# A change to a kernel

A Trainium2 kernel in raw Bass. Each change is traced through the code before it is run; then its result is given, and at the end why.

## The inputs

From the reference program:

~~~python
D_MODEL = 1024
BATCH = 1
SEQ = 256
DEPTH = 1
RET_HEADS = 8
RET_DK = 64
RET_DV = 128
RET_CHUNK = 128
ROPE_BASE = 10000.0
SB_HEADS = 8
SB_DH = 64
SB_BLOCK = 128
PEER_HEADS = 8
N_KEYS = 128
N_EXPERTS = N_KEYS * N_KEYS
PEER_TOPK = 16
PEER_DKEY = 256
PEER_CHUNK = 128
EPS = 1e-6
RET_QK = RET_HEADS * RET_DK
RET_V = RET_HEADS * RET_DV
SB_W = SB_HEADS * SB_DH
IN_SIZES = (RET_QK, RET_QK, RET_V, RET_V, SB_W, SB_W, SB_W, D_MODEL, D_MODEL)
IN_WIDTH = sum(IN_SIZES)
DEPTH_2 = 2
CHUNK = 64
N_MIXERS = 2
N_A_LAYERS = (DEPTH_2 + 1) // 2
N_B_LAYERS = DEPTH_2 // 2
SGU_CHUNK = 2 * CHUNK
SGU_HALF = D_MODEL
SGU_GROUPS = 16
SGU_GROUP_DIM = SGU_HALF // SGU_GROUPS
RWKV_HEAD_DIM = 64
RWKV_HEADS = D_MODEL // RWKV_HEAD_DIM
DECAY_LORA = 64
AAA_LORA = 64
GATE_LORA = 160
GN_EPS = 64e-5
N_SHIFT_MIX = 6
FFN_DIM = 2816
CONV_WIDTH = 3
RMS_EPS = 1e-6
_drawn_inputs = setup_inputs
def setup_inputs(seed=0):
    out = dict(first_inputs(seed))
    for name, value in second_inputs(seed + 1).items():
        if name != "x":
            out[name + "_2"] = value
    return out
def setup_inputs(seed=0):
    import zlib
    import numpy as np
    out = dict(_drawn_inputs(seed))
    spreads = {}
    factors = {'ret_k_norm': 2.995,
     'ret_group_norm': 2.78,
     'sb_q_norm': 3.978,
     'sb_k_norm': 4.257,
     'sgu_b_in_2': 3.666,
     'sgu_g_v_2': 5.213,
     'rwkv_w1_2': 8.0,
     'rwkv_w2_2': 8.0,
     'rwkv_a0_2': 3.331,
     'rwkv_a1_2': 8.0,
     'rwkv_a2_2': 8.0,
     'rwkv_k_k_2': 3.266,
     'rwkv_ln_w_2': 3.01,
     'rwkv_ln_b_2': 7.784,
     'ffn_conv_b_2': 3.216}
    for name, (base, spread) in spreads.items():
        noise = np.random.default_rng([zlib.crc32(name.encode()), seed]).standard_normal(out[name].shape)
        drawn = base * np.exp(spread * noise) if base else spread * noise
        out[name] = __import__('jax').numpy.asarray(drawn.astype(out[name].dtype))
    for name, factor in factors.items():
        out[name] = (out[name] * factor).astype(out[name].dtype)
    return out
~~~

## The kernel

This version passes the check below. Parts that the changes do not touch are left out, as marked.

~~~python
import numpy as np
import concourse.bass as bass
from concourse import mybir
P = 128
D = 1024
KT = D // P
SEQ = 256
TC = SEQ // P
HEADS = 8
DK = 64
DV = 128
N_KEYS = 128
TOPK = 16
SLOTS = HEADS * TOPK
# ... lines 15 to 19 left out
EPS = 1e-6
GN_EPS = 64e-5
MASKED = -30000.0
# ... lines 23 to 28 stand in the diff
AX = mybir.AxisListType.X
RQ, RK, RV, SQ, SK, SV, RG, GA, GB = 0, 512, 1024, 2048, 2560, 3072, 3584, 4608, 5632
PROJ_W = 6656
CONST_PARTS = [("ident", 128), ("decay", HEADS * 256), ("cos", 64), ("sin", 64), ("stick_neg", 128),
# ... lines 33 to 35 left out
CONST_AT = {}
_at = 0
for _n, _w in CONST_PARTS:
    CONST_AT[_n] = (_at, _w)
    _at += _w
CONST_W = _at
# ... lines 42 to 47 left out
for _n, _w in PARAM_PARTS:
    PARAM_AT[_n] = _at
    _at += _w
# ... lines 51 to 56 stand in the diff
L_BSB = L_BRET + N_BRET
L_WOUT = L_BSB + N_BSB
L_WQ = L_WOUT + N_WOUT
L_PEER_END = L_WQ + N_WQ
L_SIN = L_PEER_END
L_WS = L_SIN + 4
L_SOUT = L_WS + 1
L_SGU_END = L_SOUT + 2
# ... lines 65 to 73 left out
        self.uses = [0] * 8
        self.at = {}
        self.next = 0
    def take(self, name):
        b = self.next
        self.next = (b + 1) % 8
        self.at[name] = (b, self.uses[b])
# ... lines 81 to 88 left out
    def sync(self):
        self.eng.wait_ge(self.sem, self.n)
# ... lines 91 to 93 left out
def build(nc, d_x, d_const, d_param, d_rows, d_ring, d_k12, d_u, d_v, d_up, d_down, d_brow, d_final, d_out, upto=99):
    plan = BankPlan()
    sems = {}
    def S(name):
        if name not in sems:
            sems[name] = nc.alloc_semaphore(name)
        return sems[name]
    base = (nc.sbuf_base + 31) // 32 * 32
    total = (nc.sbuf_base + nc.sbuf_bytes_remaining - base) // 4
    def view(name, at, shape, dt=F32):
        return nc.alloc_sbuf_tensor_at(name, [P] + list(shape), dt, offset=base + 4 * at)
    at = 0
# ... lines 106 to 113 left out
    const = keep("const", [CONST_W])
    param = keep("param", [PARAM_W])
    k12 = keep("k12", [2, 128])
    X = keep("X", [TC, D])
    XN = keep("XN", [TC, D])
# ... lines 119 to 124 stand in the diff
    at += 1536
    RING_AT = at
    ring = view("ring", RING_AT, [RING, SLOT_W])
    ARENA_AT = RING_AT + RING * SLOT_W
    BROW_W = 3072
    BROW_AT = total - BROW_W
    ARENA_W = BROW_AT - ARENA_AT
    DECAY_AT = CONST_AT["decay"][0]
    def C(name):
        a, w = CONST_AT[name]
        return const[:, a:a + w]
# ... lines 136 to 140 left out
    cos, sin = (C(n).rearrange("p (c f) -> p c f", c=TC) for n in ("cos", "sin"))
# ... lines 142 to 151 left out
    assert a <= total, (a, BROW_AT, ARENA_W, RING_AT, total)
    SP = view("SP", XN_AT, [4, 384])
    retT = view("retT", XT_AT, [HEADS, SEQ])
    mixT = view("mixT", XN_AT, [KT, SEQ])
    Y = proj[:, :, RQ:RQ + 1024]
    scr = proj[:, :, SQ:SQ + 1024]
# ... lines 158 to 169 stand in the diff
    top_i = view("top_i", a, [TC, 16, TOPK], U32)
    a += 512
    top_if = view("top_if", a, [TC, 16, TOPK])
    a += 512
    best = view("best", a, [TC, HEADS, TOPK])
    a += 256
    pos = view("pos", a, [TC, SLOTS], U32)
    a += 256
    pos12 = view("pos12", a, [2, TC, SLOTS], U32)
    a += 512
    pos12f = view("pos12f", a, [2, TC, SLOTS])
# ... lines 181 to 197 stand in the diff
    b_s = view("b_s", BROW_AT + 2048, [8, P])
    uT = view("uT", ARENA_AT, [KT, SEQ])
    vv = view("vv", ARENA_AT + 2048, [TC, D])
    yT = view("yT", ARENA_AT + 4096, [KT, SEQ])
    sq_junk = view("sq_junk", ARENA_AT + 6144, [TC, D])
# ... lines 203 to 227 left out
        view(n, kslot[i], [PAIRS, P]) for i, n in enumerate(("m_xd", "m_yd", "m_ex", "m_x2", "m_y2", "m_x4", "m_y4", "m_r")))
    ak, rb, rk_, btok, ktok = (
        view(n, w, [PAIRS, P]) for n, w in (("ak", XT_AT), ("rb", XT_AT + 1024), ("rk_", XN_AT), ("btok", XN_AT + 1024),
                                            ("ktok", ARENA_AT + 2048 * 5 + 1024)))
# ... lines 232 to 239 left out
    PS = [nc.alloc_psum_tensor(f"bank{b}", [P, 512], F32) for b in range(8)]
    filled = [S(f"bank{b}_filled") for b in range(8)]
    drained = [S(f"bank{b}_drained") for b in range(8)]
    ring_loaded = [S(f"ring{i}_loaded") for i in range(RING)]
    release = {}
    def wait_filled(eng, name):
        b, k = plan.at[name]
        eng.wait_ge(filled[b], k + 1)
        return PS[b]
    def wait_drained(eng, name):
        b, k = plan.at[name]
        eng.wait_ge(drained[b], k + 1)
    def drain(name, ins):
        ins.then_inc(drained[plan.at[name][0]], 1)
    def wait_x(eng, i):
        if i == 0:
            for c in range(TC):
                eng.wait_ge(S(f"x{c}_loaded"), 16)
# ... lines 258 to 265 left out
        else:
            eng.wait_ge(S("experts_added" if i == 2 else "ffn_added"), 4)
    def bc(ap, shape):
        return ap.to_broadcast([P] + list(shape))
    with nc.Block() as block:
        @block.tensor
        def _(pe):
# ... lines 273 to 405 left out
            for c in range(TC):
                for g in range(4):
                    o = fill(("ps", c, g))
                    for j in range(4):
# ... lines 410 to 469 stand in the diff
            pe.wait_ge(S("experts_added"), 4)
            for j in range(2):
                cols("su", L_SIN + j, j, XT)
            for j in range(2):
                rows("sv", L_SIN + 2 + j, j, XT)
# ... lines 475 to 490 left out
            def feed_forward(l):
                transposes_of_norm(3 + 2 * l)
                for b in range(8):
                    pe.wait_ge(drained[b], plan.uses[b])
# ... lines 495 to 497 left out
                def up(n, s, loaded, reuse):
                    if reuse is not None:
                        pe.wait_ge(S("up_used"), reuse)
                    pe.wait_ge(S(f"up{s}_loaded"), loaded)
# ... lines 502 to 508 left out
                def down(n, s, loaded, last=False):
                    pe.wait_ge(S("hT_ready"), n + 1 + base_)
                    pe.wait_ge(S(f"down{s}_loaded"), loaded)
# ... lines 512 to 690 left out
        def _(sp):
            def load(n):
# ... lines 693 to 696 left out
                sp.dma_start(ring[:, n % RING, :], d_ring[n]).then_inc(ring_loaded[n % RING], 16)
            for c in range(TC):
                sp.dma_start(X[:, c, :], d_x[c * P:(c + 1) * P, :]).then_inc(S(f"x{c}_loaded"), 16)
            sp.dma_start(const[:, :], d_const).then_inc(S("const_loaded"), 16)
            sp.dma_start(param[:, :], d_param).then_inc(S("param_loaded"), 16)
            sp.dma_start(qk_gain[:, :, :], d_rows).then_inc(S("gain_loaded"), 16)
            sp.dma_start(k12[:, :, :], d_k12).then_inc(S("k12_loaded"), 16)
# ... lines 704 to 736 stand in the diff
                        load(n)
            def feed_loads(l):
                def pair(n, s, free):
                    if free is not None:
                        sp.wait_ge(S("up_filled"), free)
                    sp.dma_start(ring[:, s, :], d_up[l][n]).then_inc(S(f"up{s}_loaded"), 16)
                    if free is not None:
                        sp.wait_ge(S("hT_used"), free)
                    sp.dma_start(ring[:, 2 + s, 0:2048], d_down[l][n]).then_inc(S(f"down{s}_loaded"), 16)
# ... lines 746 to 755 left out
            if upto >= 7:
                sp.wait_ge(S("up_filled"), FBLOCKS)
                sp.wait_ge(S("hT_used"), FBLOCKS)
                for n in range(L_R, L_END):
                    if n < L_R + RING:
                        sp.dma_start(ring[:, n % RING, :], d_ring[n]).then_inc(ring_loaded[n % RING], 16)
# ... lines 762 to 779 left out
            else:
                wait_x(sp, {1: 0, 2: 1, 3: 1, 4: 2, 5: 3, 6: 4, 7: 5}[upto])
                for c in range(TC):
                    sp.wait_ge(S(f"x{c}_loaded"), 16)
# ... lines 784 to 786 left out
        def _(act):
            A = nc.scalar.activation
            step = Steps(act, S("act_steps"))
            def norm_sums(i):
                wait_x(act, i)
                for c in range(TC):
                    A(XN[:, c, :], X[:, c, :], ACT.Square, accum_out=stat[:, 2 * i + c:2 * i + c + 1]).then_inc(S("norm_ss"), 1)
                act.wait_ge(S("norm_ms"), i + 1)
                A(stat[:, 16 + 2 * i:18 + 2 * i], stat[:, 16 + 2 * i:18 + 2 * i], ACT.Sqrt).then_inc(S("norm_sd"), 1)
            def norm_turned(i, gain):
                for b in (1, 3):
                    o = wait_filled(act, ("xt", i, b))
                    for m in range(2):
                        t = A(XT[:, 2 * b + m, :], o[:, m * SEQ:(m + 1) * SEQ], ACT.Copy, scale=col(gain, 2 * b + m))
                    drain(("xt", i, b), t)
            def copy(name, dst):
                o = wait_filled(act, name)
                drain(name, A(dst, o[:, :], ACT.Copy))
# ... lines 805 to 807 left out
            if upto >= 2:
                for s in range(4):
                    act.wait_ge(S("qk_ms"), s + 1)
                    A(stat[:, 128 + 16 * s:144 + 16 * s], stat[:, 128 + 16 * s:144 + 16 * s], ACT.Sqrt).then_inc(S("qk_sd"), 1)
            for j in range(7, 13):
                for c in range(TC):
                    o = wait_filled(act, ("proj", j, c))
                    drain(("proj", j, c), A(proj[:, c, j * 512:(j + 1) * 512], o[:, :], ACT.Silu if j < 9 else ACT.Sigmoid))
# ... lines 816 to 820 left out
            for h in range(HEADS):
                o = wait_filled(act, ("ry", h))
                drain(("ry", h), A(Y[:, :, h * DV:(h + 1) * DV], o[:, 0:256].rearrange("p (c e) -> p c e", c=TC), ACT.Copy))
            act.wait_ge(S("ret_ms"), 1)
            A(stat[:, 416:432], stat[:, 416:432], ACT.Sqrt).then_inc(S("ret_sd"), 1)
            for half in range(2):
                act.wait_ge(S("minus_abs_ready"), half + 1)
                step(A(SP[:, :, :], SP[:, :, :], ACT.Exp))
                A(SP[:, :, :], SP[:, :, :], ACT.Ln, bias=C("ones")[:, 0:1]).then_inc(S("ln_ready"), 1)
# ... lines 830 to 832 left out
                A(W[:, :, :], Z[:, :, :], ACT.Exp).then_inc(S("stick_w_ready"), 1)
            for b in (1, 3):
                o = wait_filled(act, ("rt", b))
                for m in range(2):
                    t = A(retT[:, 2 * b + m, :], o[:, m * SEQ:(m + 1) * SEQ], ACT.Copy, scale=col("ret_group_norm", 2 * b + m))
                drain(("rt", b), t)
            for b in (1, 3):
                copy(("mt", b), mixT[:, 2 * b:2 * b + 2, :])
            if upto < 3:
# ... lines 842 to 876 stand in the diff
            norm_turned(2, "norm_mix0")
            for b in range(4):
                o = wait_filled(act, ("su", b))
                for m in range(2):
                    t = A(uT[:, 2 * b + m, :], o[:, m * SEQ:(m + 1) * SEQ], ACT.Gelu, bias=col("b_u", 2 * b + m))
                drain(("su", b), t)
# ... lines 883 to 887 left out
            for c in range(TC):
                A(sq_junk[:, c, :], vv[:, c, :], ACT.Square, accum_out=stat[:, 432 + c:433 + c]).then_inc(S("vv_ss"), 1)
            act.wait_ge(S("vv_ms"), 1)
            A(stat[:, 434:436], stat[:, 434:436], ACT.Sqrt).then_inc(S("vv_sd"), 1)
            if upto < 6:
                return
            def feed_forward(l):
# ... lines 895 to 898 left out
                def block_(n, s, first):
# ... lines 900 to 902 left out
                    for j in range(4):
                        z = PS[2 * s + j // 2][:, (j % 2) * SEQ:(j % 2 + 1) * SEQ]
                        tap = lambda k: param[:, bass.ds(n * 16 + (at_ + 4 * j + k), 1)]
                        A(acc[:, s, j, :], z, ACT.Identity, scale=tap(2), bias=tap(3)).then_inc(S("tap2_ready"), 1)
                    act.wait_ge(S("gate_conv"), n + (base_ + 1))
                    A(gate[:, s, :, :], acc[:, s, 0:2, :], ACT.Silu).then_inc(S("silu_ready"), 1)
# ... lines 909 to 926 left out
            drain(("lw",), A(lora[0:64, 0, :], o[0:64, 0:SEQ], ACT.Tanh))
            o = wait_filled(act, ("la",))
            drain(("la",), A(lora[0:64, 1, :], o[0:64, 0:SEQ], ACT.Copy))
            o = wait_filled(act, ("lg",))
            A(lora[:, 2, :], o[:, 0:SEQ], ACT.Sigmoid)
            drain(("lg",), A(lora[0:32, 3, :], o[0:32, SEQ:2 * SEQ], ACT.Sigmoid))
            for name, dst, bias in (("w2", sgT, "w0"), ("a2", aaT, "a0")):
                for b in range(4):
# ... lines 935 to 937 left out
                    drain((name, b), t)
# ... lines 939 to 942 left out
            A(ssT[:, :, :], ssT[:, :, :], ACT.Sqrt).then_inc(S("kk_sd"), 1)
            act.wait_ge(S("cl_ready"), 1)
            A(decT[:, :, :], clT[:, :, :], ACT.Exp).then_inc(S("exp_ready"), 1)
            A(incT[:, :, :], clT[:, :, :], ACT.Exp, scale=-1.0).then_inc(S("exp_ready"), 1)
            act.wait_ge(S("cl_before_ready"), 1)
            A(sgT[:, :, :], sgT[:, :, :], ACT.Exp).then_inc(S("exp_ready"), 1)
# ... lines 949 to 967 left out
        def _(ve):
# ... lines 969 to 1036 left out
            for h in range(HEADS):
# ... lines 1038 to 1041 left out
                drain(("rs", h), V.tensor_tensor(PT[:, h % 2, SEQ:384], o[:, SEQ:384], decay[:, h, 0:P], ALU.mult))
# ... lines 1043 to 1053 left out
            V.tensor_scalar(stat[:, 416:432], stat[:, 400:416], 1.0 / DV, EPS, ALU.mult, ALU.add).then_inc(S("ret_ms"), 1)
# ... lines 1055 to 1061 left out
            for half in range(2):
                if half:
                    ve.wait_ge(S("stick_w_ready"), half)
                for h in range(4):
# ... lines 1066 to 1069 left out
                    drain(("zs", 4 * half + h), V.tensor_scalar(Z[:, h, P:2 * P], o[:, P:2 * P], DK ** -0.5, None, ALU.mult))
# ... lines 1071 to 1075 left out
                for h in range(4):
                    o = wait_filled(ve, ("cum", 4 * half + h))
                    drain(("cum", 4 * half + h), V.tensor_tensor(Z[:, h, :], Z[:, h, :], o[:, 0:384], ALU.subtract))
                wait_drained(ve, ("cum", 4 * half + 3))
                V.tensor_copy(stat[:, 480:481], C("ones")[:, 0:1]).then_inc(S("stick_log_ready"), 1)
                o = wait_filled(ve, ("sb", half))
                drain(("sb", half), V.tensor_copy(sbT[:, 2 * half:2 * half + 2, :], o[:, :].rearrange("p (m t) -> p m t", m=2)))
            for b in (0, 2):
# ... lines 1084 to 1086 left out
                drain(("rt", b), t)
# ... lines 1088 to 1090 left out
            for j in range(2):
                for c in range(TC):
                    o = wait_filled(ve, ("ya", j, c))
                    drain(("ya", j, c), V.tensor_tensor(Y[:, c, j * 512:(j + 1) * 512], o[:, :], proj[:, c, GA + j * 512:GA + (j + 1) * 512], ALU.mult))
            for j in range(2):
                for c in range(TC):
                    o = wait_filled(ve, ("yb", j, c))
                    t_ = tmp[:, c, j * 512:(j + 1) * 512]
                    drain(("yb", j, c), V.tensor_tensor(t_, o[:, :], proj[:, c, GB + j * 512:GB + (j + 1) * 512], ALU.mult))
# ... lines 1100 to 1103 left out
                copy(("mt", b), mixT[:, 2 * b:2 * b + 2, :].rearrange("p m t -> p (m t)"))
            add_to_x("wo")
            if upto < 3:
# ... lines 1107 to 1112 stand in the diff
                for m in range(n):
                    step.mark(V.max(val(m)[:, 0:8], src(m)))
                step.sync()
# ... lines 1116 to 1125 left out
                    step.mark(V.max_index(idx(m)[:, 8:16], val(m)[:, 8:16], src(m)))
                step.sync()
            for c in range(TC):
# ... lines 1129 to 1134 stand in the diff
                                     bc(v4[:, :, 1, :].unsqueeze(2), [HEADS, TOPK, TOPK]), ALU.add))
                flat = lambda h: cand[:, c, h, :, :].rearrange("p a b -> p (a b)")
                top16(HEADS, flat, lambda h: best[:, c, h, :], lambda h: pos[:, c, h * TOPK:(h + 1) * TOPK])
                step.mark(V.tensor_scalar(pos12[:, 0, c, :], pos[:, c, :], 4, None, ALU.logical_shift_right))
                step(V.tensor_scalar(pos12[:, 1, c, :], pos[:, c, :], TOPK - 1, None, ALU.bitwise_and))
                g4 = pick[:, 2, c, :].rearrange("p (h k) -> p h k", h=HEADS)
                V.tensor_tensor(g4, best[:, c, :, :], bc(best[:, c, :, 0:1], [HEADS, TOPK]), ALU.subtract).then_inc(S("margin_ready"), 1)
                step(V.tensor_copy(pos12f[:, :, c, :], pos12[:, :, c, :]))
                i4 = top_if[:, c, :, :].rearrange("p (h j) k -> p h j k", j=2)
                for j in range(2):
                    step.mark(V.tensor_tensor(oh[:, j, :, :], bc(pos12f[:, j, c, :].unsqueeze(2), [SLOTS, TOPK]),
                                              bc(C("iota")[:, 0:TOPK].unsqueeze(1), [SLOTS, TOPK]), ALU.is_equal))
                step.sync()
                for j in range(2):
                    o4 = oh[:, j, :, :].rearrange("p (h k) a -> p h k a", h=HEADS)
                    step.mark(V.tensor_tensor(o4, o4, bc(i4[:, :, j, :].unsqueeze(2), [HEADS, TOPK, TOPK]), ALU.mult))
# ... lines 1151 to 1195 stand in the diff
            norm_turned(2, "norm_mix0")
            ve.wait_ge(S("b_v_loaded"), 16)
            ve.wait_ge(S("b_s_loaded"), 16)
            for j in range(2):
                for c in range(TC):
                    o = wait_filled(ve, ("sv", j, c))
                    drain(("sv", j, c), V.tensor_tensor(vv[:, c, j * 512:(j + 1) * 512], o[:, :], b_v[:, j * 512:(j + 1) * 512], ALU.add))
            ve.wait_ge(ring_loaded[L_WS % RING], 16 * (L_WS // RING + 1))
            V.tensor_tensor(ws[:, :, :], ring[:, L_WS % RING, 0:2048].rearrange("p (g t) -> p g t", g=16), bc(C("up_to").unsqueeze(1), [16, P]), ALU.mult).then_inc(S("ws_ready"), 1)
            ve.wait_ge(S("vv_ss"), 2)
            V.tensor_scalar(stat[:, 434:436], stat[:, 432:434], 1.0 / D, EPS, ALU.mult, ALU.add).then_inc(S("vv_ms"), 1)
            ve.wait_ge(S("vv_sd"), 1)
            step(V.reciprocal(stat[:, 436:438], stat[:, 434:436]))
            for c in range(TC):
                V.tensor_scalar(vv[:, c, :], vv[:, c, :], stat[:, 436 + c:437 + c], None, ALU.mult).then_inc(S("vv_ready"), 1)
            for b in range(4):
                wait_drained(ve, ("su", b))
            for b in range(4):
# ... lines 1214 to 1218 left out
                drain(("sp", b), t)
# ... lines 1220 to 1260 left out
            for b in range(4):
                wait_drained(ve, ("xt", 4, b))
            step.mark(V.tensor_tensor(XX[:, :, 1:SEQ], XT[:, :, 0:SEQ - 1], XT[:, :, 1:SEQ], ALU.subtract))
            step(V.tensor_scalar(XX[:, :, 0:1], XT[:, :, 0:1], -1.0, None, ALU.mult))
            for n, (mu, after) in enumerate(((0, None), (2, None), (3, ("r", 3)), (1, ("k", 3)), (4, ("v", 1, 1)), (5, ("lw",)))):
                if after:
                    wait_filled(ve, after)
                for k in range(KT):
                    V.scalar_tensor_tensor(MX[n % 2][:, k, :], XX[:, k, :], col("mu", 8 * mu + k), XT[:, k, :], ALU.mult, ALU.add).then_inc(S("mix_ready"), 1)
# ... lines 1270 to 1314 left out
            for c in range(NRC):
# ... lines 1316 to 1336 left out
                def half_copy(b, name, dst):
                    o = wait_filled(ve, (name, c, b))
                    drain((name, c, b), V.tensor_copy(dst[:, 4 * b:4 * b + 4, :], quad(o)))
# ... lines 1340 to 1368 left out
                drain(("rhs", c), V.tensor_copy(rhs8[:, :, :], eight(o)))
                o = wait_filled(ve, ("u", c))
                drain(("u", c), V.tensor_copy(u8[:, :, :], eight(o)))
                wait_filled(ve, ("y_", c))
                o = wait_filled(ve, ("ds", c))
                drain(("ds", c), V.tensor_tensor(st8[:, :, :], eight(o), st8[:, :, :], ALU.add))
                wait_drained(ve, ("ds", c))
# ... lines 1376 to 1388 left out
            V.tensor_scalar(stat[:, 128:160], stat[:, 96:128], 1.0 / DK, GN_EPS, ALU.mult, ALU.add).then_inc(S("ys_ms"), 1)
# ... lines 1390 to 1401 left out
            for p in range(PAIRS):
# ... lines 1403 to 1408 left out
                drain(("yt", p), t)
# ... lines 1410 to 1415 left out
            ve.wait_ge(S("xn_ready"), 14)
            for c in range(TC):
# ... lines 1418 to 1423 stand in the diff
            nc.gpsimd.memset(starts[:, :], 1.0).then_inc(S("starts_ones"), 1)
            g.wait_ge(S("starts_ones"), 1)
# ... lines 1426 to 1431 left out
def _constants():
    out = np.zeros((P, CONST_W), np.float32)
    def put(name, a):
        at, w = CONST_AT[name]
# ... lines 1436 to 1460 left out
def _layout(inputs):
# ... lines 1462 to 1470 left out
    at = 0
# ... lines 1472 to 1482 left out
    ring = np.concatenate([
# ... lines 1484 to 1491 left out
    params += [column(f[f"rwkv_{n}_2"][0].reshape(-1)) for n in ("w0", "a0", "k_k", "k_a", "r_k")]
    for l in range(2):
        taps = np.concatenate([f["ffn_conv_w_2"][l], f["ffn_conv_b_2"][l][None]])
        params.append(taps.reshape(4, 2, FBLOCKS, 2, P).transpose(4, 2, 1, 3, 0).reshape(P, 176))
    params = np.concatenate(params, axis=1)
# ... lines 1497 to 1504 stand in the diff
    parity = lambda a: np.repeat(a, DK, axis=0)
    ln = [parity(f[f"rwkv_ln_{n}_2"][0].reshape(PAIRS, 2, DK).transpose(1, 0, 2).reshape(2, -1)) for n in "wb"]
    bs = parity(f["sgu_b_s_2"][0].reshape(8, 2, P).transpose(1, 0, 2).reshape(2, -1))
    brow = np.concatenate([wide(f["sgu_b_in_2"][0][D:]), ln[0], ln[1], bs], axis=1)
# ... lines 1509 to 1514 left out
def _program(nc, arrays, upto=99):
# ... lines 1516 to 1526 left out
~~~

## The check

Each version is built for the chip and then run in the instruction-level simulator with its race detector on. The run must end, and the outputs must be finite and agree with the reference within bounds. A version can fail by a data race, a semaphore race, a deadlock, NaN or inf, wrong values, a read of memory that it has not written, or a refusal by the build. The simulator fills memory that was never written with NaN and refuses most reads of bytes that still belong to an earlier tile.

## Change 1, to the kernel above

~~~diff
--- before.py
+++ after.py
@@ -23,6 +23,7 @@
 KNOCKED_OUT = -3.0e38
 DECAY_SCALE = -0.6065306597126334
 F32 = mybir.dt.float32
+F32R = mybir.dt.float32r
 U32 = mybir.dt.uint32
 ALU = mybir.AluOpType
 ACT = mybir.ActivationFunctionType
@@ -51,6 +52,7 @@
 PARAM_W = _at
 RING = 4
 SLOT_W = 4096
+ROWS_RING = 8
 N_WIN, N_BRET, N_BSB, N_WOUT, N_WQ = 13, 2, 1, 2, 4
 L_WIN = 0
 L_BRET = L_WIN + N_WIN
@@ -119,6 +121,7 @@
     XN_AT = at - TC * D
     XT = keep("XT", [KT, SEQ])
     XT_AT = at - KT * SEQ
+    QK_GAIN_AT = at
     qk_gain = keep("qk_gain", [4, DK])
     stat = keep("stat", [512])
     EXTRA_AT = at
@@ -158,12 +161,11 @@
     sbT = proj[:, 0, SQ:SQ + 1024].rearrange("p (m t) -> p m t", m=4)
     a = ARENA_AT
     qT = view("qT", a, [16, SEQ])
+    oh = view("oh", a, [2, SLOTS, TOPK])
     a += 4096
     sc = view("sc", a, [TC, 16, N_KEYS])
     a += 4096
     cand = view("cand", a, [TC, HEADS, TOPK, TOPK])
-    a += 4096
-    oh = view("oh", a, [2, SLOTS, TOPK])
     a += 4096
     top_v = view("top_v", a, [TC, 16, TOPK])
     a += 512
@@ -181,17 +183,26 @@
     a += 512
     pick = view("pick", a, [3, TC, SLOTS])
     a += 768
-    assert a <= BROW_AT, (a, BROW_AT, ARENA_W, RING_AT, total)
-    pickT = view("pickT", XN_AT, [3, SEQ])
-    gates = view("gates", RING_AT, [N_KEYS, SEQ])
+    HALF_TILES = N_KEYS // 2
+    EXP_ROUND, PICK_ROUND = 6, 7
+    table = view("table", RING_AT, [N_KEYS, SEQ])
     U_AT = RING_AT + N_KEYS * SEQ
-    u_ring = view("u_ring", U_AT, [2, 2, D])
-    onehot2 = view("onehot2", U_AT + 4096, [2, 4, N_KEYS])
-    onehot1 = view("onehot1", U_AT + 4096 + 1024, [2, 4, N_KEYS])
-    v_slots = [view("v_slot0", U_AT + 4096, [2, D])[:, :, :], const[:, DECAY_AT:DECAY_AT + 2048].rearrange("p (j n) -> p j n", j=2)]
-    assert U_AT + 4096 + 2048 <= total
-    act_h = view("act_h", EXTRA_AT, [2, SEQ])
-    aT = view("aT", EXTRA_AT + 512, [2, SEQ])
+    assert RING_AT + HALF_TILES * SEQ == ARENA_AT and a <= U_AT
+    rows_at = [U_AT + D * i for i in range(ROWS_RING - 1)] + [EXTRA_AT]
+    assert U_AT + D * (ROWS_RING - 1) <= total
+    rows_raw = [view(f"rows_raw{i}", w, [D]) for i, w in enumerate(rows_at)]
+    rows_lo = [view(f"rows_lo{i}", w, [D], F32R) for i, w in enumerate(rows_at)]
+    rows_hi = [view(f"rows_hi{i}", XT_AT + D * i, [D], F32R) for i in range(2)]
+    rows_hi_f = [view(f"rows_hi_f{i}", XT_AT + D * i, [D]) for i in range(2)]
+    x_hi = view("x_hi", XN_AT, [KT, SEQ], F32R)
+    x_hi_f = view("x_hi_f", XN_AT, [KT, SEQ])
+    x_lo = view("x_lo", DECAY_AT, [KT, SEQ], F32R)
+    pickT = [view("keys1T", EXTRA_AT + D, [SEQ]), view("keys2T", EXTRA_AT + D + SEQ, [SEQ]), view("weightT", QK_GAIN_AT, [SEQ])]
+    onehot2 = view("onehot2", XN_AT, [2, 4, N_KEYS])
+    onehot1 = view("onehot1", XN_AT + 1024, [2, 4, N_KEYS])
+    a_hi = [view(f"a_hi{i}", XN_AT + SEQ * i, [SEQ], F32R) for i in range(2)]
+    a_hi_f = [view(f"a_hi_f{i}", XN_AT + SEQ * i, [SEQ]) for i in range(2)]
+    a_lo = [view(f"a_lo{i}", XN_AT + 512 + SEQ * i, [SEQ], F32R) for i in range(2)]
     b_v = view("b_v", BROW_AT, [D])
     ln_w = view("ln_w", BROW_AT + 1024, [PAIRS, DK])
     ln_b = view("ln_b", BROW_AT + 1536, [PAIRS, DK])
@@ -410,60 +421,77 @@
                         m = 4 * g + j
                         t = mm(o[:, j * P:(j + 1) * P], qT[:, m, c * P:(c + 1) * P], k12[:, m % 2, :], start=True, stop=True)
                     full(("ps", c, g), t)
+            for b in range(8):
+                used = plan.uses[b]
+                pe.wait_ge(drained[b], used)
+            pe.wait_ge(S("x_lo_ready"), 1)
+            def hidden(t, q, first):
+                o = PS[q % 4][:, 0:SEQ]
+                if not (first and q < 4):
+                    pe.wait_ge(S("hidden_used"), t - 3)
+                pe.wait_ge(S("u_hi_ready"), t + 1)
+                hi, lo = (w.rearrange("p (k e) -> p k e", k=KT) for w in (rows_hi[q % 2][:, :], rows_lo[q][:, :]))
+                for k in range(KT):
+                    mm(o, hi[:, k, :], x_hi[:, k, :], start=k == 0, stop=False)
+                    mm(o, hi[:, k, :], x_lo[:, k, :], start=False, stop=False)
+                pe.wait_ge(S("u_lo_ready"), t + 1)
+                for k in range(KT):
+                    m = mm(o, lo[:, k, :], x_hi[:, k, :], start=False, stop=k == KT - 1)
+                m.then_inc(S("hidden_filled"), 1)
+            def hidden_round(i, first=False):
+                for q in range(ROWS_RING):
+                    hidden(i * ROWS_RING + q, q, first)
+            hidden_round(0, True)
+            with pe.Fori(1, PICK_ROUND) as i:
+                hidden_round(i)
+            plan.next = 4
             for c in range(TC):
                 pe.wait_ge(S("pick_ready"), c + 1)
                 o = fill(("pk", c))
                 for j in range(3):
                     t = nc.tensor.transpose(o[:, j * P:(j + 1) * P], pick[:, j, c, :], ident)
                 full(("pk", c), t)
-            for b in range(8):
-                used = plan.uses[b]
-                pe.wait_ge(drained[b], used)
+            with pe.Fori(PICK_ROUND, N_KEYS // ROWS_RING) as i:
+                hidden_round(i)
             def gate_group(s, ready):
-                pe.wait_ge(S("onehot_ready"), ready)
+                pe.wait_ge(S("onehot1_ready"), ready)
+                pe.wait_ge(S("onehot2_ready"), ready)
                 for q in range(4):
                     t = mm(PS[s][:, q * P:(q + 1) * P], onehot2[:, s, q, :], onehot1[:, s, q, :], start=True, stop=True)
                 t.then_inc(S("gates_filled"), 1)
+            pe.wait_ge(S("hidden_used"), N_KEYS)
             gate_group(0, 1)
             gate_group(1, 2)
             with pe.Fori(1, SEQ // 8) as i:
                 for s in range(2):
-                    pe.wait_ge(S("gates_copied"), i * 2 + s - 1)
+                    pe.wait_ge(S("gates_applied"), i * 2 + s - 1)
                     gate_group(s, i * 2 + s + 1)
-            pe.wait_ge(S("gates_copied"), SEQ // 4)
+            for c in range(TC):
+                wait_drained(pe, ("pk", c))
             if upto < 4:
                 return
-            for b in range(4):
-                mm(PS[4 + b][:, :], C("zeros"), const[:, CONST_AT["cos"][0]:CONST_AT["cos"][0] + 512], start=True, stop=False, skip_group_check=True)
-            def hidden(t, q, loaded):
-                if loaded is not None:
-                    pe.wait_ge(S(f"u{q // 2}_loaded"), loaded)
-                u = u_ring[:, q // 2, q % 2, :].rearrange("p (k e) -> p k e", k=KT)
-                for k in range(KT):
-                    m = mm(PS[q % 2][:, 0:SEQ], u[:, k, :], XT[:, k, :], start=k == 0, stop=k == KT - 1)
-                m.then_inc(S("hidden_filled"), 1)
-            def output(t, q, loaded, last=False):
-                pe.wait_ge(S("aT_ready"), t + 1)
-                if loaded is not None:
-                    pe.wait_ge(S(f"v{q // 2}_loaded"), loaded)
-                for c in range(TC):
-                    for h in range(2):
-                        m = mm(PS[4 + 2 * c + h][:, :], aT[:, q % 2, c * P:(c + 1) * P], v_slots[q // 2][:, q % 2, h * 512:(h + 1) * 512],
-                               start=False, stop=last, skip_group_check=True)
-                m.then_inc(S("aT_used"), 1)
-            def four(i, first):
-                for q in range(4):
-                    if not (first and q < 2):
-                        pe.wait_ge(S("hidden_used"), i * 4 + q - 1)
-                    hidden(i * 4 + q, q, i * 16 + 16 if q % 2 == 0 else None)
-                    if q:
-                        output(i * 4 + q - 1, q - 1, i * 16 + 16 if (q - 1) % 2 == 0 else None)
-                    elif not first:
-                        output(i * 4 - 1, 3, None)
-            four(0, True)
-            with pe.Fori(1, N_KEYS // 4) as i:
-                four(i, False)
-            output(N_KEYS - 1, 3, None, last=True)
+            def output(t, q, first=False, last=False):
+                banks = [(c, h, PS[4 + 2 * c + h][:, :]) for c in range(TC) for h in range(2)]
+                rows_of = lambda w, h: w[:, h * 512:(h + 1) * 512]
+                tokens = lambda w, c: w[:, c * P:(c + 1) * P]
+                pe.wait_ge(S("v_hi_ready"), t + 1)
+                pe.wait_ge(S("a_hi_ready"), t + 1)
+                for c, h, o in banks:
+                    mm(o, tokens(a_hi[q % 2], c), rows_of(rows_hi[q % 2], h), start=first, stop=False, skip_group_check=True)
+                pe.wait_ge(S("a_lo_ready"), t + 1)
+                for c, h, o in banks:
+                    mm(o, tokens(a_lo[q % 2], c), rows_of(rows_hi[q % 2], h), start=False, stop=False, skip_group_check=True)
+                pe.wait_ge(S("v_lo_ready"), t + 1)
+                for c, h, o in banks:
+                    m = mm(o, tokens(a_hi[q % 2], c), rows_of(rows_lo[q], h), start=False, stop=last, skip_group_check=True)
+                m.then_inc(S("rows_used"), 1)
+            for q in range(ROWS_RING):
+                output(q, q, first=q == 0)
+            with pe.Fori(1, N_KEYS // ROWS_RING - 1) as i:
+                for q in range(ROWS_RING):
+                    output(i * ROWS_RING + q, q)
+            for q in range(ROWS_RING):
+                output(N_KEYS - ROWS_RING + q, q, last=q == ROWS_RING - 1)
             if upto < 5:
                 return
             transposes_of_norm(2)
@@ -704,33 +732,40 @@
             last = {1: L_BRET, 2: L_WQ, 3: L_PEER_END, 4: L_PEER_END}.get(upto, L_PEER_END)
             for n in range(last):
                 load(n)
+            if upto >= 3:
+                for j in range(N_WOUT):
+                    for c in range(TC):
+                        wait_filled(sp, ("wo", j, c))
+                for q in range(ROWS_RING):
+                    sp.dma_start(rows_raw[q][:, :], d_u[q]).then_inc(S(f"u{q}_loaded"), 16)
+                with sp.Fori(1, N_KEYS // ROWS_RING) as i:
+                    for q in range(ROWS_RING):
+                        sp.wait_ge(S("hidden_filled"), i * ROWS_RING + (q + 1 - ROWS_RING))
+                        sp.dma_start(rows_raw[q][:, :], d_u[i * ROWS_RING + q]).then_inc(S(f"u{q}_loaded"), 16)
             if upto >= 4:
-                for c in range(TC):
-                    wait_drained(sp, ("pk", c))
-                def expert(m, s, free):
-                    if free is not None:
-                        sp.wait_ge(S("hidden_filled"), free)
-                    sp.dma_start(u_ring[:, s, :, :], d_u[m]).then_inc(S(f"u{s}_loaded"), 16)
-                    if free is not None:
-                        sp.wait_ge(S("aT_used"), free)
-                    sp.dma_start(v_slots[s], d_v[m]).then_inc(S(f"v{s}_loaded"), 16)
-                sp.wait_ge(S("gates_filled"), SEQ // 4)
-                expert(0, 0, None)
-                expert(1, 1, None)
-                with sp.Fori(1, N_KEYS // 4) as i:
-                    expert(i * 2, 0, i * 4 - 2)
-                    expert(i * 2 + 1, 1, i * 4)
+                for q in range(ROWS_RING):
+                    sp.wait_ge(S("hidden_filled"), N_KEYS - ROWS_RING + q + 1)
+                    sp.dma_start(rows_raw[q][:, :], d_v[q]).then_inc(S(f"v{q}_loaded"), 16)
+                def v_rounds(start, stop):
+                    with sp.Fori(start, stop) as i:
+                        for q in range(ROWS_RING):
+                            sp.wait_ge(S("rows_used"), i * ROWS_RING + (q + 1 - ROWS_RING))
+                            sp.dma_start(rows_raw[q][:, :], d_v[i * ROWS_RING + q]).then_inc(S(f"v{q}_loaded"), 16)
+                v_rounds(1, HALF_TILES // ROWS_RING + 2)
             if upto >= 5:
-                sp.wait_ge(S("aT_ready"), N_KEYS)
-                sp.wait_ge(S("aT_used"), N_KEYS)
+                sp.wait_ge(S("rows_used"), HALF_TILES)
+                for n in range(L_SIN, L_SIN + RING):
+                    sp.dma_start(ring[:, n % RING, :], d_ring[n]).then_inc(ring_loaded[n % RING], 16)
+            if upto >= 4:
+                v_rounds(HALF_TILES // ROWS_RING + 2, N_KEYS // ROWS_RING)
+            if upto >= 5:
+                sp.wait_ge(S("rows_used"), N_KEYS)
                 sp.dma_start(b_v[:, :], d_brow[:, 0:1024]).then_inc(S("b_v_loaded"), 16)
                 sp.dma_start(b_s[:, :, :], d_brow[:, 2048:3072].rearrange("p (m t) -> p m t", m=8)).then_inc(S("b_s_loaded"), 16)
                 sp.dma_start(ln_w[:, :, :], d_brow[:, 1024:1536].rearrange("p (m v) -> p m v", m=8)).then_inc(S("ln_loaded"), 16)
                 sp.dma_start(ln_b[:, :, :], d_brow[:, 1536:2048].rearrange("p (m v) -> p m v", m=8)).then_inc(S("ln_loaded"), 16)
-                for n in range(L_SIN, L_SGU_END):
-                    if n < L_SIN + RING:
-                        sp.dma_start(ring[:, n % RING, :], d_ring[n]).then_inc(ring_loaded[n % RING], 16)
-                    elif release.get(n - RING) is None:
+                for n in range(L_SIN + RING, L_SGU_END):
+                    if release.get(n - RING) is None:
                         sp.wait_ge(S("ws_ready"), 1)
                         sp.dma_start(ring[:, n % RING, :], d_ring[n]).then_inc(ring_loaded[n % RING], 16)
                     else:
@@ -842,35 +877,60 @@
                 return
             norm_sums(1)
             norm_turned(1, "norm_ffn")
+            for b in range(4):
+                wait_drained(act, ("xt", 1, b))
+            A(x_hi[:, :, :], XT[:, :, :], ACT.Copy).then_inc(S("x_hi_ready"), 1)
             for b in range(1, 8, 2):
                 copy(("pq", b), qT[:, 2 * b:2 * b + 2, :])
             for c in range(TC):
                 for g in range(4):
                     copy(("ps", c, g), sc[:, c, 4 * g:4 * g + 4, :])
+            act.wait_ge(S("x_lo_ready"), 1)
+            def hidden_gelu(t, q):
+                act.wait_ge(S("hidden_filled"), t + 1)
+                A(table[:, t, :], PS[q % 4][:, 0:SEQ], ACT.Gelu_apprx_tanh).then_inc(S("hidden_used"), 1)
+            def hidden_round(i, first=False):
+                for q in range(ROWS_RING):
+                    t = i * ROWS_RING + q
+                    early = first and q < 2
+                    if not early:
+                        act.wait_ge(S("hidden_filled"), t - 1)
+                    act.wait_ge(S(f"u{q}_loaded"), i * 16 + 16)
+                    A(rows_hi[q % 2][:, :], rows_raw[q][:, :], ACT.Copy).then_inc(S("u_hi_ready"), 1)
+                    if not early:
+                        hidden_gelu(t - 2, (q - 2) % ROWS_RING)
+            hidden_round(0, True)
+            with act.Fori(1, EXP_ROUND) as i:
+                hidden_round(i)
             for c in range(TC):
                 act.wait_ge(S("margin_ready"), c + 1)
                 A(pick[:, 2, c, :], pick[:, 2, c, :], ACT.Exp).then_inc(S("margin_exp"), 1)
+            with act.Fori(EXP_ROUND, HALF_TILES // ROWS_RING) as i:
+                hidden_round(i)
             for c in range(TC):
                 o = wait_filled(act, ("pk", c))
-                drain(("pk", c), A(pickT[:, :, c * P:(c + 1) * P], o[:, 0:384].rearrange("p (j t) -> p j t", j=3), ACT.Copy))
-            def gate_copy(n, s, first):
-                act.wait_ge(S("gates_filled"), n + 1)
-                A(gates[:, :, bass.ds(n * 4, 4)], PS[s][:, :].rearrange("p (q n) -> p n q", q=4), ACT.Copy).then_inc(S("gates_copied"), 1)
-            with act.Fori(0, SEQ // 8) as i:
-                for s in range(2):
-                    gate_copy(i * 2 + s, s, False)
+                for j in range(3):
+                    t = A(pickT[j][:, c * P:(c + 1) * P], o[:, j * P:(j + 1) * P], ACT.Copy)
+                drain(("pk", c), t)
+            with act.Fori(HALF_TILES // ROWS_RING, N_KEYS // ROWS_RING) as i:
+                hidden_round(i)
+            for t in (N_KEYS - 2, N_KEYS - 1):
+                hidden_gelu(t, t % ROWS_RING)
             if upto < 4:
                 return
-            def expert_gelu(t, s, first):
-                act.wait_ge(S("hidden_filled"), t + 1)
-                if not first:
-                    act.wait_ge(S("aT_ready"), t - 1)
-                A(act_h[:, s, :], PS[s][:, 0:SEQ], ACT.Gelu_apprx_tanh).then_inc(S("hidden_used"), 1)
-            expert_gelu(0, 0, True)
-            expert_gelu(1, 1, True)
-            with act.Fori(1, N_KEYS // 2) as i:
-                for s in range(2):
-                    expert_gelu(i * 2 + s, s, False)
+            def output_round(i, first=False):
+                for q in range(ROWS_RING):
+                    t = i * ROWS_RING + q
+                    act.wait_ge(S(f"v{q}_loaded"), i * 16 + 16)
+                    if not (first and q < 2):
+                        act.wait_ge(S("rows_used"), t - 1)
+                    A(rows_hi[q % 2][:, :], rows_raw[q][:, :], ACT.Copy).then_inc(S("v_hi_ready"), 1)
+                    if first and q == 0:
+                        act.wait_ge(S("gates_applied"), SEQ // 4)
+                    A(a_hi[q % 2][:, :], table[:, t, :], ACT.Copy).then_inc(S("a_hi_ready"), 1)
+            output_round(0, True)
+            with act.Fori(1, N_KEYS // ROWS_RING) as i:
+                output_round(i)
             if upto < 5:
                 return
             norm_sums(2)
@@ -1107,6 +1167,8 @@
                 return
             norm_rows(1)
             norm_turned(1, "norm_ffn")
+            ve.wait_ge(S("x_hi_ready"), 1)
+            V.tensor_tensor(x_lo[:, :, :], XT[:, :, :], x_hi_f[:, :, :], ALU.subtract).then_inc(S("x_lo_ready"), 1)
             for b in range(0, 8, 2):
                 copy(("pq", b), qT[:, 2 * b:2 * b + 2, :].rearrange("p m t -> p (m t)"))
             def top16(n, src, val, idx):
@@ -1129,6 +1191,8 @@
                 for g in range(4):
                     wait_drained(ve, ("ps", c, g))
                 top16(16, lambda m: sc[:, c, m, :], lambda m: top_v[:, c, m, :], lambda m: top_i[:, c, m, :])
+                if c:
+                    step.sync()
                 step.mark(V.tensor_copy(top_if[:, c, :, :], top_i[:, c, :, :]))
                 v4 = top_v[:, c, :, :].rearrange("p (h j) k -> p h j k", j=2)
                 step(V.tensor_tensor(cand[:, c, :, :, :], bc(v4[:, :, 0, :].unsqueeze(3), [HEADS, TOPK, TOPK]),
@@ -1151,45 +1215,47 @@
                 step.sync()
                 for j in range(2):
                     step.mark(V.tensor_reduce(pick[:, j, c, :], oh[:, j, :, :], AX, ALU.add))
+                step.sync()
+            for c in range(TC):
+                g4 = pick[:, 2, c, :].rearrange("p (h k) -> p h k", h=HEADS)
                 ve.wait_ge(S("margin_exp"), c + 1)
                 step(V.tensor_reduce(stat[:, 448:456], g4, AX, ALU.add))
                 step(V.reciprocal(stat[:, 464:472], stat[:, 448:456]))
                 V.tensor_tensor(g4, g4, bc(stat[:, 464:472].unsqueeze(2), [HEADS, TOPK]), ALU.mult).then_inc(S("pick_ready"), 1)
             for c in range(TC):
                 wait_drained(ve, ("pk", c))
-            def one_hots(n, s, first):
-                if not first:
-                    ve.wait_ge(S("gates_filled"), n - 1)
+            ve.wait_ge(S("hidden_filled"), N_KEYS)
+            def weighted_rows(n, s):
                 for q in range(4):
-                    of = lambda j: pickT[:, j, bass.ds(n * 4 + q, 1)]
-                    V.tensor_scalar(onehot2[:, s, q, :], C("iota"), of(1), None, ALU.is_equal)
+                    of = lambda j: pickT[j][:, bass.ds(n * 4 + q, 1)]
                     t = V.tensor_scalar(onehot1[:, s, q, :], C("iota"), of(0), of(2), ALU.is_equal, ALU.mult)
-                t.then_inc(S("onehot_ready"), 1)
-            one_hots(0, 0, True)
-            one_hots(1, 1, True)
-            with ve.Fori(1, SEQ // 8) as i:
+                t.then_inc(S("onehot1_ready"), 1)
+            def apply_gates(n, s):
+                ve.wait_ge(S("gates_filled"), n + 1)
+                h = table[:, :, bass.ds(n * 4, 4)]
+                V.tensor_tensor(h, PS[s][:, :].rearrange("p (q n) -> p n q", q=4), h, ALU.mult).then_inc(S("gates_applied"), 1)
+            for s in range(2):
+                weighted_rows(s, s)
+            ve.wait_ge(S("hidden_used"), N_KEYS)
+            with ve.Fori(0, SEQ // 8 - 1) as i:
                 for s in range(2):
-                    one_hots(i * 2 + s, s, False)
+                    apply_gates(i * 2 + s, s)
+                    weighted_rows(i * 2 + (s + 2), s)
+            for s in range(2):
+                apply_gates(SEQ // 4 - 2 + s, s)
             if upto < 4:
                 return
-            def gated(t, s, first):
-                ve.wait_ge(S("hidden_used"), t + 1)
-                if not first:
-                    ve.wait_ge(S("aT_used"), t - 1)
-                V.tensor_tensor(aT[:, s, :], act_h[:, s, :], gates[:, t, :], ALU.mult).then_inc(S("aT_ready"), 1)
-            ve.wait_ge(S("gates_copied"), SEQ // 4)
-            gated(0, 0, True)
-            gated(1, 1, True)
-            with ve.Fori(1, N_KEYS // 2) as i:
-                for s in range(2):
-                    gated(i * 2 + s, s, False)
+            with ve.Fori(0, N_KEYS // ROWS_RING) as i:
+                for q in range(ROWS_RING):
+                    ve.wait_ge(S("v_hi_ready"), i * ROWS_RING + (q + 1))
+                    V.tensor_tensor(rows_lo[q][:, :], rows_raw[q][:, :], rows_hi_f[q % 2][:, :], ALU.subtract).then_inc(S("v_lo_ready"), 1)
             def add_open_banks(sem, ready, count):
                 ve.wait_ge(S(ready), count)
                 for c in range(TC):
                     for h in range(2):
                         x = X[:, c, h * 512:(h + 1) * 512]
                         V.tensor_tensor(x, PS[4 + 2 * c + h][:, :], x, ALU.add).then_inc(S(sem), 1)
-            add_open_banks("experts_added", "aT_used", N_KEYS)
+            add_open_banks("experts_added", "rows_used", N_KEYS)
             if upto < 5:
                 return
             norm_rows(2)
@@ -1418,6 +1484,32 @@
                 V.tensor_tensor(XN[:, c, :], XN[:, c, :], g_final[:, :], ALU.mult).then_inc(S("out_ready"), 1)
         @block.gpsimd
         def _(g):
+            if upto < 3:
+                return
+            with g.Fori(0, N_KEYS // ROWS_RING) as i:
+                for q in range(ROWS_RING):
+                    g.wait_ge(S("u_hi_ready"), i * ROWS_RING + (q + 1))
+                    nc.gpsimd.tensor_tensor(rows_lo[q][:, :], rows_raw[q][:, :], rows_hi_f[q % 2][:, :], ALU.subtract).then_inc(S("u_lo_ready"), 1)
+            for c in range(TC):
+                wait_drained(g, ("pk", c))
+            g.wait_ge(S("hidden_filled"), N_KEYS)
+            def rows_of_keys2(n, s):
+                for q in range(4):
+                    t = nc.gpsimd.tensor_scalar(onehot2[:, s, q, :], C("iota"), pickT[1][:, bass.ds(n * 4 + q, 1)], None, ALU.is_equal)
+                t.then_inc(S("onehot2_ready"), 1)
+            for s in range(2):
+                rows_of_keys2(s, s)
+            with g.Fori(1, SEQ // 8) as i:
+                for s in range(2):
+                    g.wait_ge(S("gates_filled"), i * 2 + (s - 1))
+                    rows_of_keys2(i * 2 + s, s)
+            if upto < 4:
+                return
+            with g.Fori(0, N_KEYS // ROWS_RING) as i:
+                for q in range(ROWS_RING):
+                    t = i * ROWS_RING + q
+                    g.wait_ge(S("a_hi_ready"), i * ROWS_RING + (q + 1))
+                    nc.gpsimd.tensor_tensor(a_lo[q % 2][:, :], table[:, t, :], a_hi_f[q % 2][:, :], ALU.subtract).then_inc(S("a_lo_ready"), 1)
             if upto < 7:
                 return
             g.wait_ge(S("vst_loaded"), 16 * 8)
@@ -1497,8 +1589,8 @@
     assert params.shape == (P, PARAM_W)
     rows = np.stack([f[n][0] for n in ("ret_q_norm", "ret_k_norm", "sb_q_norm", "sb_k_norm")])
     k12 = np.stack([f["peer_sub_keys_1"][0].T, f["peer_sub_keys_2"][0].T], axis=1)
-    u = f["peer_u"][0].reshape(N_KEYS // 2, 2, N_KEYS, KT, P).transpose(0, 4, 1, 3, 2).reshape(N_KEYS // 2, P, 2, D)
-    v = f["peer_v"][0].reshape(N_KEYS // 2, 2, N_KEYS, D).transpose(0, 2, 1, 3)
+    u = f["peer_u"][0].reshape(N_KEYS, N_KEYS, KT, P).transpose(0, 3, 2, 1).reshape(N_KEYS, P, D)
+    v = f["peer_v"][0].reshape(N_KEYS, N_KEYS, D)
     up = f["ffn_w_up_2"].reshape(2, KT, P, 2, FBLOCKS, 256).transpose(0, 4, 2, 3, 1, 5).reshape(2, FBLOCKS, P, SLOT_W)
     down = f["ffn_w_down_2"].reshape(2, FBLOCKS, 2, P, D).transpose(0, 1, 3, 2, 4).reshape(2, FBLOCKS, P, 2 * D)
     wide = lambda a: np.broadcast_to(a.reshape(1, -1), (P, a.size))
~~~

### Trace

1. Inventory, in diff order.
 - Names: `F32R`, and `ROWS_RING = 8`. `QK_GAIN_AT` marks the 256 words of `qk_gain`.
 - Views: `oh` moves to `ARENA_AT`, the address of `qT`. `table` [128,256] covers the ring and 16384 arena words. Eight row slots, `rows_hi` over XT, `x_hi` over XN and `x_lo` over decay are new. `pickT` splits in three, and the one-hots and `a_hi`/`a_lo` go to XN.
 - PE: split matmuls on banks 0-3, `pk` on banks 4-5, gates on banks 0-1, outputs on banks 4-7.
 - SP: row loads `u{q}`, `v{q}`, and early loads of `L_SIN`.
 - ACT: x_hi, high parts, gelu into `table`, Exp between rounds, a_hi.
 - DVE: x_lo, an extra sync, a second margin loop, gates in place, v low parts.
 - GpSimd: u low parts, `onehot2`, a_lo.
 - Host: u and v are laid out one tile each.

2. Space. The arena adds 4096+4096+4096+3·512+256+256+512+512+768 = 16128 words, at most 16384, so `a <= U_AT` holds. The old assert guaranteed ARENA_AT+20224+3072 = ARENA_AT+23296 <= total. The new one needs ARENA_AT+16384+7168 = ARENA_AT+23552, which is 256 words (1 KiB) more. CONST_PARTS and PARAM_PARTS are partly left out, so the total cannot be formed. This stays a small open risk.

3. `x_hi`. ACT waits for all four `xt,1` drains, so XT is complete and the XN reads by the transposes have ended. DVE waits on `x_hi_ready`, then writes `x_lo` over decay. The last printed decay read is the `rs` multiply, much earlier. Both DVE inputs start at partition 0. PE waits on `x_lo_ready`. These orders are all explicit.

4. `rows_hi` over XT. Could PE still read XT for the queries? ACT has copied every `ps` bank, and those matmuls follow the `pq` matmuls on PE, which complete in order. `act.wait_ge(S("x_lo_ready"), 1)` covers the DVE read. The same `ps` copies show that the wq ring slots are free before `table[:, 0, :]` is written.

5. Row slots. Tile 8 goes to slot 0, where SP waits `hidden_filled >= 1`. Tile 0's last matmul needed `u_lo_ready >= 1`, so ACT, GpSimd and PE are all finished with the slot. A middle tile, 60 (i=7, q=4), waits 53. Tile 127 waits 120. Each semaphore has one DMA in flight. `rows_hi[q % 2]` at t=2 waits 1 and at t=127 waits 126, each meaning tile t-2 is finished.

6. Banks 0-3. PE at t=4 waits `hidden_used >= 1`; at t=127 it waits 124, so gelu 123 has left bank 3. ACT runs gelu t-2, and t=8 runs gelu 6 on bank 2. The last two gelus follow the loops.

7. Is there a cycle around `pk`? ACT does rounds 0-5, then waits for margins, which DVE produces without any hidden tile. ACT rounds 6-7 reach t=58 and want `hidden_filled >= 57`. PE must first transpose `pick`, which needs `pick_ready`, and that needs the Exp already issued. ACT drains `pk` after round 7, while PE does not wait for that drain until after the gates. No cycle closes.

8. Upper half of `table`. Tile 64 overlies `oh`, and tiles 124 to 126 overlie `pick`. ACT writes tile 64 only in round 8, after `wait_filled(act, ("pk", c))` for both c. The transposes have then read `pick`, and DVE is past its selection work.

9. `oh` over `qT` needs a closer look. PE runs `for c in range(TC): for g in range(4)` and reads `qT[:, m, c * P:(c + 1) * P]`, so the reads for c=1 come after all of c=0. DVE at c=0 waits only on `wait_drained(ve, ("ps", c, g))`, the four drains of c=0. It then selects and writes `oh[:, j, :, :]` with `is_equal`. `oh` is 2·128·16 = 4096 words, the whole of qT, including columns 128-255 of every m. What orders this write after the reads of `ps,1,0` to `ps,1,3`?

10. Candidates for that order. The `ps` groups take eight successive banks, so drains of c=0 are in different banks from those of c=1. ACT's drain of `ps,0,3` says nothing about a later matmul. `step.sync()` counts DVE's own steps. `margin_ready` is only incremented by DVE, and `margin_exp` has moved to the later loop. The x_lo exchange happens earlier. The wait for `ps,1,g` stands at the start of DVE's second trip, after the first `oh` writes. The left-out lines inside `top16` serve both c and are not seen; the printed loop has no such wait. The old code had `oh` at its own 4096 words, so it did not need this order. The access pair is unordered by any printed semaphore. In elapsed time DVE first does 16 rows of top-16 plus eight more, so PE will normally have finished; values should survive, but the conflict in order remains.

11. The added `if c: step.sync()` and the sync after the reductions. The c=1 trip rewrites `oh` only after the c=0 reductions have finished. The `pick` values complete before `pick_ready`, so PE reads settled data.

12. Gates. `onehot2` and `onehot1` overwrite x_hi after `hidden_filled >= 128`. GpSimd at n=2 waits `gates_filled >= 1`, and at n=63 waits 62. DVE builds n+2 after `apply_gates(n)` has waited n+1. PE group 2 waits `gates_applied >= 1`, and group 63 waits 62. DVE reads one PSUM input and one SBUF input, and GpSimd touches no PSUM, so the operands are legal.

13. Outputs. The v load of slot 0 waits `hidden_filled >= 121`. ACT rewrites `rows_hi` after gelu 127, hence after all hidden tiles. `a_hi` over `onehot2` waits `gates_applied >= 64`. Output t signals `rows_used` after the high and low parts, and t=2 waits 1. Banks 4-5 were drained of `pk` first. Only tile 0 has `start`, once per bank, which suits the PSUM page's rule that the first matmul of a group clears the bits.

14. Ring reload. At `rows_used >= 64`, tiles 0-63 have been read by ACT and GpSimd, because outputs waited on `a_lo_ready`. These are exactly the four ring slots. The brow loads wait for 128.

15. Arithmetic. High·high, high·low and low·high are summed, and only low·low is omitted, so values should agree. The host u becomes [tile, p, k, e], matching the `(k e)` rearrangement.

16. Weighing. The handoffs for slots, banks and gates close. The fault met first is DVE's c=0 `oh` write against PE's c=1 `qT` reads, with no printed wait between them. A detector that goes by semaphore order should report it; one that needs overlap in time would miss it. Space is a lesser doubt. The forecast is a data race.

Verdict before the run: it fails with a data race (chance of passing: 37 in 100).

### Result

The version read memory that it had not written, or went out of bounds.

~~~text
RuntimeError: Attempt to read data for sbuf tensor x_hi_f_101 (id: 58) accessed memory that's potentially conflicting with
  - x_hi_100 (line 106, 
~~~

## Trying a fix

The message, cut after its first listed owner, says that a read through `x_hi_f` touched bytes belonging to `x_hi`; 106 is the allocation line in `view`, not an access. ACT writes 2048 words at `XN_AT` through `x_hi`, and DVE then subtracts through `x_hi_f`, a separate tensor on the same bytes. Semaphores order the pair, but `x_hi_f` itself was never written. The added `_f` views set this off. `rows_hi_f` and `a_hi_f` repeat the slip in three later subtractions. Each low part must be computed by reading the tensor that ACT wrote, so the subtractions take the float32r views directly and the unused aliases go. The run stopped before step 9's separate conflict, `oh` over `qT`; DVE therefore also waits for the `ps` drains of the last c before its first `oh` write.

~~~diff
--- before.py
+++ after.py
@@ -194,7 +194,5 @@
     rows_lo = [view(f"rows_lo{i}", w, [D], F32R) for i, w in enumerate(rows_at)]
     rows_hi = [view(f"rows_hi{i}", XT_AT + D * i, [D], F32R) for i in range(2)]
-    rows_hi_f = [view(f"rows_hi_f{i}", XT_AT + D * i, [D]) for i in range(2)]
     x_hi = view("x_hi", XN_AT, [KT, SEQ], F32R)
-    x_hi_f = view("x_hi_f", XN_AT, [KT, SEQ])
     x_lo = view("x_lo", DECAY_AT, [KT, SEQ], F32R)
     pickT = [view("keys1T", EXTRA_AT + D, [SEQ]), view("keys2T", EXTRA_AT + D + SEQ, [SEQ]), view("weightT", QK_GAIN_AT, [SEQ])]
@@ -202,5 +200,4 @@
     onehot1 = view("onehot1", XN_AT + 1024, [2, 4, N_KEYS])
     a_hi = [view(f"a_hi{i}", XN_AT + SEQ * i, [SEQ], F32R) for i in range(2)]
-    a_hi_f = [view(f"a_hi_f{i}", XN_AT + SEQ * i, [SEQ]) for i in range(2)]
     a_lo = [view(f"a_lo{i}", XN_AT + 512 + SEQ * i, [SEQ], F32R) for i in range(2)]
     b_v = view("b_v", BROW_AT, [D])
@@ -1169,5 +1166,5 @@
             norm_turned(1, "norm_ffn")
             ve.wait_ge(S("x_hi_ready"), 1)
-            V.tensor_tensor(x_lo[:, :, :], XT[:, :, :], x_hi_f[:, :, :], ALU.subtract).then_inc(S("x_lo_ready"), 1)
+            V.tensor_tensor(x_lo[:, :, :], XT[:, :, :], x_hi[:, :, :], ALU.subtract).then_inc(S("x_lo_ready"), 1)
             for b in range(0, 8, 2):
                 copy(("pq", b), qT[:, 2 * b:2 * b + 2, :].rearrange("p m t -> p (m t)"))
@@ -1206,4 +1203,6 @@
                 step(V.tensor_copy(pos12f[:, :, c, :], pos12[:, :, c, :]))
                 i4 = top_if[:, c, :, :].rearrange("p (h j) k -> p h j k", j=2)
+                for g in range(4):
+                    wait_drained(ve, ("ps", TC - 1, g))
                 for j in range(2):
                     step.mark(V.tensor_tensor(oh[:, j, :, :], bc(pos12f[:, j, c, :].unsqueeze(2), [SLOTS, TOPK]),
@@ -1249,5 +1248,5 @@
                 for q in range(ROWS_RING):
                     ve.wait_ge(S("v_hi_ready"), i * ROWS_RING + (q + 1))
-                    V.tensor_tensor(rows_lo[q][:, :], rows_raw[q][:, :], rows_hi_f[q % 2][:, :], ALU.subtract).then_inc(S("v_lo_ready"), 1)
+                    V.tensor_tensor(rows_lo[q][:, :], rows_raw[q][:, :], rows_hi[q % 2][:, :], ALU.subtract).then_inc(S("v_lo_ready"), 1)
             def add_open_banks(sem, ready, count):
                 ve.wait_ge(S(ready), count)
@@ -1490,5 +1489,5 @@
                 for q in range(ROWS_RING):
                     g.wait_ge(S("u_hi_ready"), i * ROWS_RING + (q + 1))
-                    nc.gpsimd.tensor_tensor(rows_lo[q][:, :], rows_raw[q][:, :], rows_hi_f[q % 2][:, :], ALU.subtract).then_inc(S("u_lo_ready"), 1)
+                    nc.gpsimd.tensor_tensor(rows_lo[q][:, :], rows_raw[q][:, :], rows_hi[q % 2][:, :], ALU.subtract).then_inc(S("u_lo_ready"), 1)
             for c in range(TC):
                 wait_drained(g, ("pk", c))
@@ -1510,5 +1509,5 @@
                     t = i * ROWS_RING + q
                     g.wait_ge(S("a_hi_ready"), i * ROWS_RING + (q + 1))
-                    nc.gpsimd.tensor_tensor(a_lo[q % 2][:, :], table[:, t, :], a_hi_f[q % 2][:, :], ALU.subtract).then_inc(S("a_lo_ready"), 1)
+                    nc.gpsimd.tensor_tensor(a_lo[q % 2][:, :], table[:, t, :], a_hi[q % 2][:, :], ALU.subtract).then_inc(S("a_lo_ready"), 1)
             if upto < 7:
                 return
~~~

Each high part is now read through the tensor that wrote it, at unchanged addresses and after the same semaphores. The `ps` waits cannot close a cycle: ACT makes those copies before it waits for `x_lo_ready` or any margin. The new risk is a float32r operand in DVE and GpSimd subtractions, which the build might refuse or round. Aliases on left-out lines and the arena's lifetimes could still hide another fault. A pass is somewhat more likely than not. Chance of passing: 60 in 100.

The patched version passed the check.

The run confirms that reading `x_hi`, `rows_hi` and `a_hi` directly satisfies the check; float32r operands were accepted on DVE and GpSimd (the patched version was not run on a chip). For the reported fault the patch only quiets the check: the same bytes are read at the same addresses after the same semaphores. The split matmuls stay. The `ps` waits add more order than PE's reads need, since they include ACT's copies. No run tested that hunk alone, so its need is not proven.

## Why change 1 failed

The rule comes from the check's text: most reads are refused when their bytes still belong to another tensor. Before the change PE read `XT` and `u_ring` under the names that were written, and no high part existed, so nothing needed a float32 second name for a float32r tensor.

On a chip both names are one start address, and the write is ordered before the read by the semaphore on the `A(...)` that produces it. The reported fault is therefore the checker's objection only (not run on a chip).

The trace in hindsight. Step 3 stopped short. It says of `x_hi` that "These orders are all explicit", which is true, but it never compared the name written with the name read, so it missed the check's other condition. Steps 5 and 13 passed over the same pattern in the row and activation parts.

Step 12's operands stand: the patched version keeps them and passes.

The `oh` over `qT` conflict of steps 9 and 10 is sound on the printed lines, though those inside `top16` are partly left out, but the first run stopped before reaching it, and the patched version orders the pair, so no run shows it. Step 16 is false where it calls this the fault met first and forecasts a data race: DVE reads `x_hi_f` before any `oh` write, and the run stopped there. Step 2's space doubt is closed, since the build reached simulation.

To carry over. When a change lays separately allocated tensors on overlapping bytes, whether or not their dtypes differ, check for each read that the bytes were last written under that same tensor. Ordering by semaphore does not satisfy this simulator's ownership rule, while reading through the written tensor passed.
